# A change to a kernel

A Trainium2 kernel in raw Bass. Each change is traced through the code before it is run; then its result is given, and at the end why.

## The inputs

From the reference program:

~~~python
D_MODEL = 1024
BATCH = 1
SEQ = 1024
DEPTH = 1
DEC_BATCH = 8
DEC_SEQ = 8
PAST_LEN = 1024
PAGE_SIZE = 128
SB_HEADS = 8
SB_HEAD_DIM = 64
SB_WIDTH = SB_HEADS * SB_HEAD_DIM
Q_BLOCK = 128
SB_BIAS_INIT = -6.0
SSM_INNER = D_MODEL
SSM_HEAD_DIM = 64
SSM_HEADS = SSM_INNER // SSM_HEAD_DIM
SSM_GROUPS = 2
SSM_STATE = 128
CONV_WIDTH = 4
SSM_CHUNK = 128
CONV_DIM = SSM_INNER + 2 * SSM_GROUPS * SSM_STATE
PEER_HEADS = 8
PEER_KEYS = 128
PEER_EXPERTS = PEER_KEYS * PEER_KEYS
PEER_KEY_DIM = 256
PEER_TOPK = 16
PEER_TOKEN_BLOCK = 128
EPS = 1e-6
IN_SPLIT_SIZES = (SB_WIDTH, SB_WIDTH, SB_WIDTH, SSM_INNER, CONV_DIM, SSM_HEADS, D_MODEL, D_MODEL)
IN_PROJ_COLS = 3 * SB_WIDTH + SSM_INNER + CONV_DIM + SSM_HEADS + 2 * D_MODEL
kernel_name = 'hybrid_stickbreak_ssd_peer_decode_step'
~~~

The reference program's inputs, by name, type and shape:

~~~text
x_prompt: float32 [1, 1024, 1024]
x_sample: float32 [8, 8, 1024]
cache_k: float32 [1, 80, 128, 8, 64]
cache_v: float32 [1, 80, 128, 8, 64]
state_conv: float32 [1, 8, 3, 1536]
state_ssm: float32 [1, 8, 16, 64, 128]
page_table: int32 [8, 8]
c_prompt: float32 [1, 1024]
c_sample: float32 [8, 1024]
norm1_w: float32 [1, 1024]
norm2_w: float32 [1, 1024]
w_ada: float32 [1, 1024, 6144]
b_ada: float32 [1, 6144]
w_in: float32 [1, 1024, 6160]
sb_bias: float32 [1, 8]
conv_w: float32 [1, 4, 1536]
conv_b: float32 [1, 1536]
dt_bias: float32 [1, 16]
a_log: float32 [1, 16]
d_skip: float32 [1, 16]
ssm_norm_w: float32 [1, 1024]
w_br_attn: float32 [1, 512, 1024]
w_br_ssm: float32 [1, 1024, 1024]
w_out: float32 [1, 1024, 1024]
peer_w_query: float32 [1, 1024, 2048]
peer_keys1: float32 [1, 128, 128]
peer_keys2: float32 [1, 128, 128]
peer_u: float32 [1, 16384, 1024]
peer_v: float32 [1, 16384, 1024]
norm_f_w: float32 [1024]
~~~

## The kernel

This version passes the check below. Parts that the changes do not touch are left out, as marked.

~~~python
from contextlib import ExitStack, contextmanager
import numpy as np
import concourse.bass as bass
from concourse import mybir
ALU = mybir.AluOpType
ACT = mybir.ActivationFunctionType
AX = mybir.AxisListType
F32 = mybir.dt.float32
F16 = mybir.dt.float16
I32 = mybir.dt.int32
U32 = mybir.dt.uint32
P = 128
D = 1024
KC = D // P
# ... lines 15 to 21 left out
HEADS, HD = 8, 64
# ... lines 23 to 34 left out
EH, TOPK, NK = 8, 16, 128
GRP = 4
NGRP = NK // GRP
# ... lines 38 to 42 left out
FULL = EH * TOPK
BLOCKS = 2
NROWS = BLOCKS * FULL
# ... lines 46 to 48 left out
NFIRST = FEW * TOPK
NCAND = NFIRST + (TOPK - FEW) * FEW
NSUB = P // SUB
LEAD, FIRST, TURN, TAIL = 8, 16, 32, 8
# ... lines 53 to 60 stand in the diff
MOD_FIRST = 2 * KC
NMOD = 6 * KC
C_ONE, C_NEG, C_NTRI, C_TRI, C_STRICT, C_ID, C_IOTA, C_BTRI, C_BSTRICT, C_SEQ, C_PAIR, C_SIDE = (
    0, 128, 256, 384, 512, 640, 768, 896, 960, 1024, 1032, 1096)
# ... lines 65 to 69 left out
class Chain:
    def __init__(self, eng, sem, passed=None):
        self.eng, self.sem, self.passed, self.base, self.n = eng, sem, passed, 0, 0
# ... lines 73 to 84 left out
    def turns(self, i, count, per):
# ... lines 86 to 88 left out
        assert self.n == per, (self.n, per)
# ... lines 90 to 102 left out
    same = r // LS == q // LS
# ... lines 104 to 111 left out
def build(nc, a):
    with ExitStack() as top:
        taken = []
        def sem(name):
            taken.append(nc.alloc_semaphore(name=name))
            return taken[-1]
        def keep(name, shape, dt=F32):
            return top.enter_context(nc.sbuf_tensor(name, shape, dt))
        s = dict(
# ... lines 121 to 129 left out
            v_tops=keep("v_tops", [P, NK]),
# ... lines 131 to 153 left out
        s["row_v"], s["row_u"] = keep("row_v", [P, NROWS], U32), keep("row_u", [P, NROWS], U32)
        s["row_gate"], s["row_coef"] = keep("row_gate", [P, NROWS]), keep("row_coef", [P, NROWS])
# ... lines 156 to 158 left out
                nc.sbuf_tensor("onehot_space", [P, 7 * SUB * NK], F16) as s["onehots"], \
# ... lines 160 to 180 left out
class Norm:
    def __init__(self, nc, sem, name, src, squares, s, psum, chunks=KC, rstd=None, splits=SPLITS):
# ... lines 183 to 197 left out
    def roots(self, act):
        for i, (t0, n) in enumerate(self.splits):
# ... lines 200 to 219 left out
    def vector(self, dve):
        for i, (t0, n) in enumerate(self.splits):
            dve.wait_ge(self.rooted, i + 1)
            r = self.rstd[:, t0:t0 + n]
            dve.reciprocal(r, r).then_inc(self.scaled, 1)
        dve.wait_ge(self.scaled, len(self.splits))
# ... lines 226 to 252 left out
class Sweep:
    def __init__(self, nc, ctx, sem, name, tops, ring, spare=()):
        self.tops, self.ring = tops, ring
        fresh = ring - len(spare)
        own = ctx.enter_context(nc.sbuf_tensor(name + "_sweep", [P, fresh, KC * P], F32)) if fresh else None
        self.buf = list(spare) + [own[:, r, :] for r in range(fresh)]
        self.loaded = [sem(f"{name}_sweep_in{r}") for r in range(ring)]
        self.swept, self.passed = sem(name + "_swept"), sem(name + "_sweep_passed")
    def load(self, pool, n, src):
        if n >= self.ring:
            pool.wait_ge(self.swept, n - self.ring + 1)
        pool.dma_start(self.buf[n % self.ring], src).then_inc(self.loaded[n % self.ring], 16)
    def load_turn(self, eng, turn, per, k, src):
        if not isinstance(turn, int) or turn * per + k >= self.ring:
            eng.wait_ge(self.swept, turn * per + (k - self.ring + 1))
        eng.dma_start(self.buf[k % self.ring], src).then_inc(self.loaded[k % self.ring], 16)
    def wait_loaded(self, eng, turn, per, k):
        eng.wait_ge(self.loaded[k % self.ring], turn * (16 * per // self.ring) + 16 * (k // self.ring + 1))
    def vector(self, dve, turn, per, k, first=0):
        self.wait_loaded(dve, turn, per, k)
        dve.sem_inc(self.passed, 1)
        n = turn * per + (first + k)
        out = self.tops[:, n:n + 1] if isinstance(n, int) else self.tops[:, bass.ds(n, 1)]
        dve.tensor_reduce(out, self.buf[k % self.ring], AX.X, ALU.max, apply_absolute_value=True).then_inc(self.swept, 1)
class Turned:
# ... lines 278 to 280 left out
        self.rows = ctx.enter_context(nc.sbuf_tensor(name + "_rows", [P, 2, D], F32))
        self.turned, self.taken = sem(name + "_turned"), sem(name + "_turn_taken")
        self.stored = [sem(f"{name}_rows_out{r}") for r in range(2)]
    def load(self, pool, n, src):
        if n >= self.sweep.ring:
            pool.wait_ge(self.turned, (n - self.sweep.ring + 1) * self.FILLS)
        self.sweep.load(pool, n, src)
    def tensor(self, pe, turn, per, k, fill):
        at = k * self.FILLS + fill
# ... lines 290 to 293 left out
        src = self.sweep.buf[k % self.sweep.ring]
# ... lines 295 to 298 left out
    def scalar(self, act, turn, per, k, fill, first=0):
        at, slot = k * self.FILLS + fill, k % 2
# ... lines 301 to 305 left out
        if fill == self.FILLS - 1:
            act.wait_ge(self.taken, turn * (per * self.FILLS) + at + 1 + len(self.banks))
            n = turn * per + (first + k)
            to = self.a["u_rows"][n] if isinstance(n, int) else self.a["u_rows"][bass.ds(n, 1)].rearrange(
# ... lines 310 to 358 left out
def product(pe, bank, left, right, first, last):
    for x, parts in ((0, (0, 1)), (1, (0,))):
        for q, (t0, n) in enumerate(SPLITS):
# ... lines 362 to 369 left out
def ada_phase(nc, a, s, sem):
# ... lines 371 to 373 left out
    with ExitStack() as ctx:
        ring = ctx.enter_context(nc.sbuf_tensor("ada_ring", [P, MOD_FIRST, KC, P], F32))
        cond = ctx.enter_context(nc.sbuf_tensor("cond", [P, KC, N], F32))
        rows = ctx.enter_context(nc.sbuf_tensor("mod_rows", [N, MOD_FIRST, P], F32))
# ... lines 378 to 382 left out
        x_in = [sem(f"x_in{k}") for k in range(2)]
# ... lines 384 to 389 left out
        with nc.Block() as block:
            @block.sync
            def _(sp):
# ... lines 393 to 400 left out
                for k in range(KC):
                    sp.dma_start(s["x"][:, k, :], a["x"][:, k, :]).then_inc(x_in[k * 2 // KC], 16)
# ... lines 403 to 406 left out
            def _(act):
                act.wait_ge(small_in, 48)
                act.activation(cond_act[:, :, :], cond[:, :, :], ACT.Silu).then_inc(cond_ready, 1)
                norm.scalar(act, x_in)
# ... lines 411 to 446 left out
def project_phase(nc, a, s, sem):
    TURNS = NCH // RING
    with ExitStack() as ctx:
        def sb(name, shape):
            return ctx.enter_context(nc.sbuf_tensor(name, shape, F32))
        ring, w_in = s["w_in"], s["w_in_loaded"]
# ... lines 453 to 488 left out
        TAIL_SWEEPS = [V_TAIL * t // (TILES + 1) for t in range(TILES + 2)]
# ... lines 490 to 493 left out
        sweep = Sweep(nc, ctx, sem, "proj", s["u_tops"], 4, [s["rstd"][:, 0:KC * P]])
        v_sweep = Sweep(nc, ctx, sem, "proj_v", s["v_tops"], 4, sweep.buf)
        to_rows = Turned(nc, ctx, sem, "proj", a, s, sweep, [ps_v[:, :]])
        with nc.Block() as block:
            @block.gpsimd
            def _(pool):
                for n in range(SWEPT):
                    to_rows.load(pool, n, a["u"][n].rearrange("p k e -> p (k e)"))
                pool.wait_ge(sweep.swept, SWEPT)
                pool.wait_ge(to_rows.turned, SWEPT * Turned.FILLS)
                for n in range(V_TAIL):
                    at = V_STEPS + n
                    v_sweep.load(pool, n, a["v"][at // GRP, :, at % GRP, :])
            @block.sync
            def _(sp):
# ... lines 509 to 511 left out
                with sp.Fori(1, TURNS) as i:
# ... lines 513 to 534 left out
            def _(pe):
                def turn(i, last, swept=None):
                    for u in range(RING):
# ... lines 538 to 540 left out
                        for k in range(KC):
                            if isinstance(i, int) and u == 0:
# ... lines 543 to 546 left out
                            if swept is not None and k % 2 == 0:
                                to_rows.tensor(pe, swept, PASS, 2 * u + k // 4, k // 2 % 2)
# ... lines 549 to 555 left out
                with pe.Fori(1, CH_X // RING) as i:
                    turn(i, False, i)
                with pe.Fori(CH_X // RING, CH_G // RING) as i:
                    turn(i, False)
                with pe.Fori(CH_G // RING, TURNS - 1) as i:
                    turn(i, False, i - LATE_SWEEP)
                turn(TURNS - 1, True, TURNS - 1 - LATE_SWEEP)
                pe.wait_ge(wide_in, 48)
                pe.wait_ge(wv_split, KC // 2)
                pe.wait_ge(to_rows.taken, SWEPT * Turned.FILLS + 1)
# ... lines 566 to 578 left out
            def _(act):
# ... lines 580 to 595 left out
                def take(i, func, row0, dest, swept, last=False):
                    for u in range(RING):
                        b = u % 2
                        for f in range(2 * Turned.FILLS):
                            to_rows.scalar(act, swept, PASS, 2 * u + f // 2, f % 2)
# ... lines 601 to 607 left out
                        for j, (t0, n) in enumerate(SPLITS):
# ... lines 609 to 618 left out
                def lead_wv(x):
                    if x == 0:
                        act.wait_ge(w_split, TURNS * RING)
# ... lines 622 to 630 left out
                with act.Fori(CH_Z // RING, CH_X // RING) as i:
# ... lines 632 to 634 left out
                with act.Fori(CH_X // RING, CH_G // RING) as i:
                    act.wait_ge(unit_ready, i + 1)
                    for u in range(RING):
                        b = u % 2
                        for j, (t0, n) in enumerate(SPLITS):
# ... lines 640 to 656 left out
                with act.Fori(CH_G // RING, TURNS - 1) as i:
                    take(i, ACT.Sigmoid, 0, a["proj"], i - LATE_SWEEP)
                take(TURNS - 1, ACT.Sigmoid, 0, a["proj"], TURNS - 1 - LATE_SWEEP, True)
# ... lines 660 to 665 left out
                to_rows.end(act, SWEPT)
            @block.vector
            def _(dve):
# ... lines 669 to 681 left out
                def take_scales(i):
                    scales.take(dve, link.link, i)
                    if isinstance(i, int) and i == 0:
# ... lines 685 to 716 left out
                def passing(swept, *ks):
                    for k in ks:
                        sweep.vector(dve, swept, PASS, k)
                def turn(i, work=None, swept=None):
# ... lines 721 to 724 left out
                    if swept is not None:
                        passing(swept, 0, 1, 2, 3)
# ... lines 727 to 729 left out
                    if swept is not None:
                        passing(swept, 4, 5)
# ... lines 732 to 734 left out
                    if swept is not None:
                        passing(swept, 6)
                    split(i + 1, 2)
                    if swept is not None:
                        passing(swept, 7)
# ... lines 740 to 744 left out
                def set_unit(i):
                    dve.wait_ge(banks_free, i * (RING * NS) + 2 * NS)
                    if isinstance(i, int) and i == 0:
# ... lines 748 to 762 left out
                turn(0, swept=0)
                n = CH_X // RING - 1
                with dve.Fori(0, n) as i, link.turns(i, n, PER):
                    turn(i + 1, swept=i + 1)
# ... lines 767 to 769 left out
                with dve.Fori(0, n) as i, link.turns(i, n, PER + 6 * RING):
                    turn(i + CH_X // RING, lambda u: convolve(i * RING + u))
                n = TURNS - 1 - CH_G // RING
                with dve.Fori(0, n) as i, link.turns(i, n, PER):
                    turn(i + CH_G // RING, swept=i + CH_X // RING)
                set_unit(TURNS - 1)
                last = CH_X // RING + n
                assert SWEPT == (last + 1) * PASS
# ... lines 778 to 789 left out
                for t in range(TILES + 1):
# ... lines 791 to 794 left out
                    for k in range(TAIL_SWEEPS[t], TAIL_SWEEPS[t + 1]):
                        v_sweep.vector(dve, 0, PASS, k, V_STEPS)
# ... lines 797 to 799 left out
def attend_phase(nc, a, s, sem):
    with ExitStack() as ctx:
        def sb(name, shape):
            return ctx.enter_context(nc.sbuf_tensor(name, shape, F32))
# ... lines 804 to 873 left out
        V_PASS = V_STEPS // (HEADS // 2)
        v_sweep = Sweep(nc, ctx, sem, "attend_v", s["v_tops"], 4)
        V_LOAD_AT = {step: k for k, step in enumerate((*range(1, 9), *range(13, 21)))}
        V_SWEEP_AT = {step: k for k, step in enumerate((*range(3, 11), *range(16, 24)))}
        assert len(V_LOAD_AT) == len(V_SWEEP_AT) == V_PASS and V_PASS % GRP == 0
        def rounds(eng, body):
            for u in range(2):
                body(0, u)
            with eng.Fori(1, HEADS // 2) as i:
                for u in range(2):
                    body(i, u)
        with nc.Block() as block:
            @block.sync
            def _(sp):
                def load_pages(c, part):
                    for q in range(part * NSEQ // 2, (part + 1) * NSEQ // 2):
                        for j in range(NPAGE):
                            at = q * NPAGE + j
                            page = sp.value_load(pages[0:1, at:at + 1], min_val=0, max_val=POOL - 1)
                            part_of = slice(c, c + 1) if isinstance(c, int) else bass.ds(c, 1)
                            src = a["cache_k"][bass.ds(page, 1), :, part_of, :].rearrange("o p c k -> (o p) (c k)")
                            sp.dma_start(kp[:, q, j, :], src).then_inc(k_in[part], 16)
                def load(h, u):
                    row = h * HD if isinstance(h, int) else bass.ds(h * HD, HD)
                    rows = slice(row, row + HD) if isinstance(h, int) else row
                    sp.dma_start(q[:, u, :], q_rows[rows, 0:SEQ]).then_inc(qk_in[u], 16)
                    sp.dma_start(k[:, u, :], k_rows[rows, 0:SEQ]).then_inc(qk_in[u], 16)
# ... lines 901 to 910 left out
                with sp.Fori(1, HEADS // 2) as i:
# ... lines 912 to 915 left out
                    for u in range(2):
                        sp.wait_ge(pv_done, (i - 1) * (2 * NSTEP) + (u + 1) * NSTEP)
                        load(i * 2 + u, u)
# ... lines 919 to 925 left out
            def _(pool):
                def fetch(h, u):
                    cols = bass.ds(h * HD, HD) if not isinstance(h, int) else slice(h * HD, h * HD + HD)
                    pool.tensor_copy(v[:, u, :, :], s["v_tok"][:, 0:TILES, cols]).then_inc(v_ready, 1)
                def fetch_pages(c, part):
                    cols = slice(c * P, (c + 1) * P) if isinstance(c, int) else bass.ds(c * P, P)
# ... lines 932 to 948 left out
                with pool.Fori(1, HEADS // 2) as i:
# ... lines 950 to 1093 left out
            def _(dve):
# ... lines 1095 to 1141 left out
                def sample(i, u, n):
                    if isinstance(i, int) and u == 0:
                        new_part(n)
                    z = zp[:, :].rearrange("p (j r) -> p j r", r=P)
                    at = SLOTS_OF_FIRST if isinstance(i, int) else SLOTS
# ... lines 1147 to 1150 left out
                    if step == at["soften"]:
                        dve.wait_ge(s_logged, i + 1)
                        if isinstance(i, int):
                            dve.wait_ge(new_ready, 2)
                        heads = slice(2 * i, 2 * i + 2) if isinstance(i, int) else bass.ds(i * 2, 2)
# ... lines 1156 to 1166 left out
                def head(i, u):
                    base = i * (2 * NSTEP) + u * NSTEP
                    bias = bias_v[:, u:u + 1]
                    dve.tensor_copy(bias, s["par"][:, bass.ds(i * 2 + (u + W_SB), 1)] if not isinstance(i, int) else
# ... lines 1171 to 1212 left out
                    for n in range(NSTEP):
# ... lines 1214 to 1219 left out
                        if u * NSTEP + n in V_SWEEP_AT:
                            v_sweep.vector(dve, i, V_PASS, V_SWEEP_AT[u * NSTEP + n])
# ... lines 1222 to 1224 left out
                with dve.Fori(1, HEADS // 2) as i, link.turns(i - 1, HEADS // 2 - 1, per):
# ... lines 1226 to 1228 left out
            def _(act):
# ... lines 1230 to 1234 left out
                def keep_scores(i):
                    act.wait_ge(zp_done, i * 2 + 2)
                    at = slice(i, i + 1) if isinstance(i, int) else bass.ds(i, 1)
# ... lines 1238 to 1256 left out
                def take_past(i):
                    act.wait_ge(o_turned, i + 1)
                    at = slice(i, i + 1) if isinstance(i, int) else bass.ds(i, 1)
# ... lines 1260 to 1265 left out
                def sample(i, u, n):
                    first = isinstance(i, int) and u == 0
# ... lines 1268 to 1275 left out
                    at = SLOTS_OF_FIRST if isinstance(i, int) else SLOTS
# ... lines 1277 to 1285 left out
                def load_v(i, k):
                    g = i * (V_PASS // GRP) + k // GRP
                    src = a["v"][g, :, k % GRP, :] if isinstance(i, int) else a["v"][
                        bass.ds(g, 1), :, k % GRP, :].rearrange("o p d -> p (o d)")
                    v_sweep.load_turn(act, i, V_PASS, k, src)
                def head(i, u):
                    base = i * (2 * NSTEP) + u * NSTEP
                    bias = bias_a[:, u:u + 1]
                    act.copy(bias, s["par"][:, bass.ds(i * 2 + (u + W_SB), 1)] if not isinstance(i, int) else
# ... lines 1295 to 1328 left out
                    for half in range(2):
                        cols = slice(half * HALF, (half + 1) * HALF)
                        act.dma_start(a["o"][bass.ds(at, HD) if not isinstance(i, int) else slice(at, at + HD), cols],
# ... lines 1332 to 1334 left out
                rounds(act, head)
def ssd_phase(nc, a, s, sem):
    with ExitStack() as ctx:
        def sb(name, shape):
            return ctx.enter_context(nc.sbuf_tensor(name, shape, F32))
        def ps(name, cols):
            return ctx.enter_context(nc.psum_tensor(name, [P, cols], F32))
# ... lines 1342 to 1379 left out
        ring = sb("ada_rest", [P, RING, KC, P])
# ... lines 1381 to 1723 left out
def merge_phase(nc, a, s, sem):
    with ExitStack() as ctx:
        def sb(name, shape):
            return ctx.enter_context(nc.sbuf_tensor(name, shape, F32))
# ... lines 1728 to 1747 left out
                 for g in range(NG)]
        norm = Norm(nc, sem, "norm2", x, y, s, ps)
        PASS = 4
# ... lines 1751 to 1756 stand in the diff
            @block.gpsimd
# ... lines 1758 to 1765 stand in the diff
                sp.dma_start(o[:, :, :], a["o"].rearrange("(c p) t -> p c t", p=P)).then_inc(o_in, 16)
                def branch(m, u):
                    sp.dma_start(wa[:, u, :, :], a["w_attn"][m]).then_inc(br_in[u], 16)
# ... lines 1769 to 1774 left out
                with sp.Fori(1, KC // 2) as i:
# ... lines 1776 to 1781 left out
                with sp.Fori(1, KC // 2) as i:
# ... lines 1783 to 1786 left out
                sp.dma_start(a["x_mid"], x[:, :, :]).then_inc(x_out, 16)
                sp.wait_ge(x_out, 16)
            @block.tensor
            def _(pe):
# ... lines 1791 to 1795 left out
                with pe.Fori(0, KC // 2) as i:
                    for u in range(2):
                        pe.wait_ge(br_in[u], (i + 1) * 64)
                        for j, (t0, n) in enumerate(SPLITS):
# ... lines 1800 to 1806 left out
                        for j, (t0, n) in enumerate(SPLITS):
# ... lines 1808 to 1816 left out
                with pe.Fori(0, KC // 2) as i:
                    for u in range(2):
                        pe.wait_ge(out_in[u], (i + 1) * 16)
                        pe.wait_ge(mix_taken, i * 2 + u + 1)
                        for j, (t0, n) in enumerate(SPLITS):
# ... lines 1822 to 1829 left out
            def _(act):
# ... lines 1831 to 1835 left out
                with act.Fori(0, 2 * KC) as i:
                    for at in range(PASS * Turned.FILLS):
                        to_rows.scalar(act, i, PASS, at // Turned.FILLS, at % Turned.FILLS, SWEPT)
# ... lines 1839 to 1841 left out
                to_rows.end(act, SWEPT)
            @block.vector
            def _(dve):
                link = Chain(dve, chain)
                def passing(step, *ks):
                    for k in ks:
                        sweep.vector(dve, step, PASS, k, SWEPT)
# ... lines 1849 to 1858 left out
                with dve.Fori(0, KC // 2) as i:
                    for u in range(2):
                        dve.wait_ge(br_in[u], (i + 1) * 64)
                        for j, (t0, n) in enumerate(SPLITS):
                            passing(i * 2 + u, *((0, 1), (2,), (3,))[j])
                            dve.wait_ge(br_done, i * (2 * NS) + u * NS + j + 1)
                            hm = h[:, bass.ds(i * 2 + u, 1), t0:t0 + n].rearrange("p o t -> p (o t)")
                            dve.tensor_tensor(part[:, j, 0:n], ps[:, j, 0:n],
                                              gates[:, u, 0, t0:t0 + n], ALU.mult)
                            ins = dve.tensor_tensor(hm, ps[:, NS + j, 0:n], gates[:, u, 1, t0:t0 + n], ALU.mult)
# ... lines 1869 to 1874 stand in the diff
                        m = i * 2 + u
                        passing(i * 2 + (KC + u), *range(PASS))
                        dve.wait_ge(mix_done, i * (2 * NS) + (u + 1) * NS)
                        gate = s["mod"][:, bass.ds(m + 2 * KC, 1), :].rearrange("p o q -> p (o q)")
                        xm = x[:, bass.ds(m, 1), :].rearrange("p o t -> p (o t)")
                        src = [(t0, ps[:, u * NS + j, 0:min(n, SEQ - t0)]) for j, (t0, n) in enumerate(SPLITS)]
# ... lines 1881 to 1883 left out
                        for k in range(Q_PASS):
                            query_sweep.vector(dve, m, Q_PASS, k, NK)
                norm.vector(dve)
                modulated(dve, link, s, x, h, W_N2, 3 * KC, 4 * KC, h_scaled)
def query_phase(nc, a, s, sem):
    with ExitStack() as ctx:
        def sb(name, shape, dt=F32):
            return ctx.enter_context(nc.sbuf_tensor(name, shape, dt))
        K2, NT, RQ, WIDE = 2 * EH, TILES + 1, 4, 2
# ... lines 1893 to 1906 left out
        h_hi, h_split, chain = sem("h_hi"), sem("h_split"), sem("query_chain")
        wq_hi, wq_split = sem("wq_hi"), sem("wq_split")
        scales = Scales(nc, sb, sem, s, scale_ps)
        S_H, S_U, S_W = 0, 1, 2
# ... lines 1911 to 1918 stand in the diff
                for n in range(V_LATE):
                    at = NK - V_LATE + n
                    v_sweep.load(pool, n, a["v"][at // GRP, :, at % GRP, :])
            @block.sync
            def _(sp):
# ... lines 1924 to 1928 left out
                for c in range(K2):
                    if c + RQ < K2:
                        if c < WIDE:
                            sp.wait_ge(q_done, (c + 1) * NS)
                        else:
                            sp.wait_ge(wq_split, c - WIDE + 1)
# ... lines 1935 to 1938 left out
                for r in range(2):
                    sp.wait_ge(sc_out[r], 16 * K2 // 2)
            @block.tensor
            def _(pe):
                def queries(c, beside=None):
                    if c < WIDE:
                        pe.wait_ge(wq_in[c], 16)
                    else:
                        pe.wait_ge(h_split, KC)
                        pe.wait_ge(wq_split, c - WIDE + 1)
                    for q, (t0, n) in enumerate(SPLITS):
                        at = c * NS + q
                        pe.wait_ge(q_taken, at + 1)
                        for k in range(KC):
                            if c < WIDE:
# ... lines 1954 to 1961 left out
                def scores(c):
                    pe.wait_ge(q_taken, 4 + (c + 1) * NS)
                    for b, (t0, t1) in enumerate(BANK):
# ... lines 1965 to 1975 left out
                for c in range(2, K2):
                    queries(c, lambda: scores(c - 1))
                scores(K2 - 1)
            @block.scalar
            def _(act):
                def take(c):
                    if c >= 2:
                        act.wait_ge(sc_done, (c - 1) * 3)
                    for q, (t0, n) in enumerate(SPLITS):
                        at = c * NS + q
                        act.wait_ge(q_done, at + 1)
                        unit = units[:, Q_UNIT:Q_UNIT + 1] if c >= WIDE else 1.0
                        act.activation(qh[:, c % 2, t0:t0 + n], q_ps[:, at % 4, 0:n], ACT.Copy,
                                       scale=unit).then_inc(q_taken, 1)
                def lead_part(c):
                    act.wait_ge(wq_in[c % RQ], 16 * (c // RQ + 1))
                    if c >= WIDE + 2:
# ... lines 1993 to 2000 left out
                lead_part(WIDE)
                take(1)
                lead_part(WIDE + 1)
                for c in range(WIDE, K2):
                    take(c)
                    if c + 2 < K2:
                        lead_part(c + 2)
                    if c < WIDE + 2:
                        k = c - WIDE
# ... lines 2010 to 2013 left out
            def _(dve):
                link = Chain(dve, chain)
                def take(c):
                    if c >= 2:
                        dve.wait_ge(sc_out[c % 2], 16 * (c // 2))
                    for b, (t0, t1) in enumerate(BANK):
# ... lines 2020 to 2068 left out
                def rest_part(c):
                    dve.wait_ge(wq_hi, c - WIDE + 1)
# ... lines 2071 to 2077 left out
                rest_part(WIDE)
                take(0)
                rows_top(0)
                rest_part(WIDE + 1)
                for c in range(1, K2):
                    if WIDE < c < WIDE + 3:
                        k = c - WIDE - 1
                        dve.wait_ge(s["u_hi"], k + 1)
                        dve.scalar_tensor_tensor(u16[:, 1, k, :, :], u[:, k, :, :], units[:, U_SCALE:U_SCALE + 1],
                                                 u16[:, 0, k, :, :], ALU.mult, ALU.subtract).then_inc(s["u_split"], 1)
                    take(c)
# ... lines 2089 to 2097 stand in the diff
U_SCALE, DOT_UNIT, A_SCALE, A_UNIT, V_SCALE, V_UNIT, W_SCALE, Q_UNIT = range(8)
class Spot:
    def __init__(self, i, n):
        self.i, self.n = i, n
    def chunk(self, per=1, off=0, to=1):
        n = (self.n + off) // to * per
        return n if self.i is None else self.i * (TURN // to * per) + n
def dots_phase(nc, a, s, sem):
    with ExitStack() as ctx:
        def sb(name, shape, dt=F32):
            return ctx.enter_context(nc.sbuf_tensor(name, shape, dt))
        K2, HK = 2 * EH, EH * TOPK
        sc, rest_sc = (s["scores"][:, x * K2 * NK:(x + 1) * K2 * NK].rearrange("p (c n) -> p c n", n=NK)
                       for x in range(2))
        top_d = sb("top", [P, K2, TOPK])
        top_id = sb("top_i", [P, K2, TOPK], U32)
        top_f = sb("top_f", [P, K2, TOPK], F16)
# ... lines 2115 to 2119 left out
        hit = s["scores"][:, K2 * NK:].bitcast(F16).rearrange("p (e x j) -> p e x j", e=2, j=TOPK)
# ... lines 2121 to 2125 left out
        row_dot = sb("row_dot", [P, NROWS])
# ... lines 2127 to 2162 left out
        w_in, g_in = sem("first_w_in"), sem("first_g_in")
        v_hi, v_split, weighed, a_hi, a_split = (
# ... lines 2165 to 2169 left out
        TURNS = (NK - LEAD - FIRST - TAIL) // TURN
# ... lines 2171 to 2194 left out
        assert sum(ROWS_FIRST) + (DENSE - 1) * sum(ROWS_TURN) + sum(ROWS_TAIL) == NROWS, (
            sum(ROWS_FIRST), sum(ROWS_TURN), sum(ROWS_TAIL))
        with nc.Block() as block:
            @block.sync
            def _(sp):
# ... lines 2200 to 2212 left out
                with sp.Fori(0, TURNS) as i:
# ... lines 2214 to 2238 left out
            def _(pool):
                for n in range(NROWS):
# ... lines 2241 to 2248 left out
            def _(pe):
# ... lines 2250 to 2276 left out
                def dots(at, beside=None):
                    pe.wait_ge(u_split, at.chunk(off=1))
                    for q, (t0, n) in enumerate(DSPLITS):
# ... lines 2280 to 2292 left out
                for x in range(FIRST):
                    if x == 4:
                        scales.turn(pe, 0)
# ... lines 2296 to 2302 stand in the diff
                            def beside(q):
                                if x == 0 and q == 0:
                                    turn(t)
# ... lines 2306 to 2316 left out
            def _(act):
# ... lines 2318 to 2324 left out
                def gelu(at, beside=None):
# ... lines 2326 to 2328 left out
                    for q, (t0, n) in enumerate(DSPLITS):
# ... lines 2330 to 2364 left out
                def lead_a(j):
                    act.wait_ge(weighed, j + 1)
# ... lines 2367 to 2387 left out
                with act.Fori(0, TURNS) as i:
# ... lines 2389 to 2401 left out
                for x in range(TAIL):
# ... lines 2403 to 2418 left out
                    if x == TAIL - 2:
                        lead_v(1)
                        lead_v(GRP - 1)
                        act.wait_ge(row_dotted, NROWS)
                        act.activation(row_dot[:, :], row_dot[:, :], ACT.Gelu_apprx_tanh).then_inc(row_acted, 1)
            @block.vector
            def _(dve):
# ... lines 2426 to 2452 left out
                def select(t, piece):
# ... lines 2454 to 2456 left out
                    if piece == 0:
                        dve.wait_ge(sc_in, d * 16 + 16)
                        dve.sem_inc(passed, 1)
                        largest8(top, 0, sc, K2)
# ... lines 2461 to 2463 left out
                    if piece == 2:
                        places8(top_i, top, 0, sc, rest_sc, range(EH, K2))
                    if piece == 3:
# ... lines 2467 to 2469 left out
                        largest8(top, 8, rest_sc, K2)
                    if piece == 4:
                        apart()
                        places8(top_i, top, 8, rest_sc, None, range(K2))
# ... lines 2474 to 2490 left out
                    if piece == 10:
# ... lines 2492 to 2495 left out
                        for n, (by, op) in enumerate(((4, ALU.logical_shift_right), (15, ALU.bitwise_and),
# ... lines 2497 to 2581 left out
                rows = iter(range(NROWS))
# ... lines 2583 to 2585 left out
                def scale_v(piece):
                    if piece == 0:
                        link.link(dve.tensor_reduce(scales.tops[:, 0:1], s["v_tops"][:, :], AX.X, ALU.max))
# ... lines 2589 to 2638 left out
                def weigh(j):
# ... lines 2640 to 2643 left out
                    dve.tensor_tensor(x, x, by_block(group["g"][:, j, :]), ALU.mult).then_inc(weighed, 1)
# ... lines 2645 to 2659 left out
def sums_phase(nc, a, s, sem):
    with ExitStack() as ctx:
        def sb(name, shape, dt=F32):
            return ctx.enter_context(nc.sbuf_tensor(name, shape, dt))
# ... lines 2664 to 2683 left out
        g_in = sem("g_in")
        weighed, a_hi, a_split, v_hi, v_split = (
            sem("weighed"), sem("a_hi"), sem("a_split"), sem("v_hi"), sem("v_split"))
# ... lines 2687 to 2690 left out
        MOVED = PER - HELD
        WORKED = NGRP - 2
        big = [s["h"][:, :, TD + x * P:TD + (x + 1) * P] for x in range(BLOCKS)]
# ... lines 2694 to 2700 stand in the diff
            sem("y_final"), sem("y_out"), sem("dense_gated"), sem("rows_gated"))
        squares_added, rows_squared, rows_folded = sem("squares_added"), sem("rows_squared"), sem("rows_folded")
        squares = s["onehots"][:, 0:6 * TD].bitcast(F32).rearrange("p (r t) -> p r t", t=TD)
# ... lines 2704 to 2711 left out
        def x_of(k):
            return x_slots[k // 3][:, k % 3 * T:(k % 3 + 1) * T]
# ... lines 2714 to 2719 left out
        def rounds(eng, turn, first=0):
            for r in range(2 * first):
                turn(r, r % 2, r // 2)
            with eng.Fori(first, LOOPS) as i:
                for r in range(2):
                    turn(i * 2 + r, r, i)
            turn(LAST - 1, 0, LOOPS)
            turn(LAST, 1, LOOPS)
        with nc.Block() as block:
            @block.sync
            def _(sp):
                def load_v(g, r):
                    sp.dma_start(v[r][:, :, :], a["v"][g]).then_inc(v_in[r], 16)
                def load_w(g, r):
                    cols = slice(g * GRP, (g + 1) * GRP) if isinstance(g, int) else bass.ds(g * GRP, GRP)
                    sp.dma_start(w[r].rearrange("p b e t -> p b (e t)"),
                                 a["w"][:, :, cols, :].rearrange("b p e t -> p b (e t)")).then_inc(w_in[r], 16)
                def load_g(g):
                    cols = slice(g * GRP, (g + 1) * GRP) if isinstance(g, int) else bass.ds(g * GRP, GRP)
                    sp.dma_start(gl[:, :, :], a["g"][cols, :, :].rearrange("e p t -> p e t")).then_inc(g_in, 16)
# ... lines 2740 to 2745 stand in the diff
                    for k in range(KC):
                        if k == 0:
# ... lines 2748 to 2770 stand in the diff
                sp.wait_ge(y_out, 16 * KC)
            @block.tensor
            def _(pe):
# ... lines 2774 to 2784 left out
                def total(g, r, i):
                    pe.wait_ge(v_split, g * GRP + GRP)
                    pe.wait_ge(a_split, g * GRP + GRP)
                    for m in range(KC):
                        for q, (t0, n) in enumerate(DSPLITS):
# ... lines 2790 to 2792 left out
                            begins = not held(at) or isinstance(g, int) and g == 0
                            ends = not held(at) or isinstance(g, int) and g == LAST
# ... lines 2795 to 2800 left out
                            if isinstance(g, int) and g == LAST and m in (2, 3):
                                back(m * ND - 4 + q)
                pe.sem_inc(sum_done, PER)
                rounds(pe, total, 1)
# ... lines 2805 to 2812 left out
                for k in (0, *range(DVE_ADDS + 1, KC)):
# ... lines 2814 to 2817 left out
                    for q, (t0, n) in enumerate(DSPLITS):
# ... lines 2819 to 2823 left out
            def _(act):
# ... lines 2825 to 2827 left out
                def lead_a(g, r, j):
                    act.wait_ge(weighed, g * GRP + j + 1)
# ... lines 2830 to 2838 left out
                def turn(g, r, i):
                    if not isinstance(g, int) or g < LAST:
# ... lines 2841 to 2845 left out
                rounds(act, turn)
# ... lines 2847 to 2856 left out
                act.wait_ge(weighed, NGRP * GRP)
# ... lines 2858 to 2872 left out
            def _(dve):
                link = Chain(dve, chain)
                def weigh(g, r, i, js):
                    for j in js:
# ... lines 2877 to 2880 left out
                        dve.tensor_tensor(x, x, flat(gl[:, j, :]), ALU.mult).then_inc(weighed, 1)
# ... lines 2882 to 2892 left out
                def add(g, m):
                    for q, (t0, n) in enumerate(DSPLITS):
                        at = m * ND + q
                        if held(at) and g < LAST:
# ... lines 2897 to 2904 left out
                        ins.then_inc(held_taken if held(at) else sum_taken, 1)
                def add_row(n):
                    dve.wait_ge(row_in[n % RR], 16 * (n // RR + 1))
                    dve.wait_ge(row_added, n + 1)
# ... lines 2909 to 2918 stand in the diff
                        rest_v(n, o, range(GRP))
                    if m == KC // 2 + 2:
                        rest_a(n, o, range(GRP))
# ... lines 2922 to 2932 stand in the diff
                                add_row(x)
                        if more:
                            if m < 2:
                                weigh(n, o, k, (2 * m, 2 * m + 1))
# ... lines 2937 to 2941 left out
                        if g == LAST:
                            gated(m)
                            if m == ROWS_GATED:
                                gated_rows()
                            if 1 < m < 2 + DVE_ADDS:
# ... lines 2947 to 2953 stand in the diff
                    dve.scalar_tensor_tensor(to, to, s["mod"][:, 5 * KC + k, 0:1], x_of(k)[:, 0:TD], ALU.mult,
# ... lines 2955 to 2960 stand in the diff
                    for k in range(KC):
                        to = acc[:, k, TD:SEQ]
                        dve.scalar_tensor_tensor(to, to, s["mod"][:, 5 * KC + k, 0:1], x_of(k)[:, TD:SEQ],
                                                 ALU.mult, ALU.add)
                    link.wait(link.base + link.n)
                    for k in range(KC):
                        to = acc[:, k, SEQ:T]
                        ins = dve.tensor_tensor(to, to, x_of(k)[:, SEQ:T], ALU.add)
# ... lines 2969 to 2975 left out
                for done in (weighed, v_split, a_split):
# ... lines 2977 to 2987 left out
                    dve.scalar_tensor_tensor(x, x, s["par"][:, W_NF + k:W_NF + k + 1], s["rstd"][:, :], ALU.mult,
                                             ALU.mult).then_inc(y_ready, 1)
            @block.gpsimd
# ... lines 2991 to 2996 stand in the diff
                    pool.indirect_dma_start(
                        row[n % RR], None, a["v"].rearrange("g p j d -> (g p j) d"),
                        bass.IndirectOffsetOnAxis(s["row_v"][:, n:n + 1], axis=0)).then_inc(row_in[n % RR], 16)
                for n in range(NROWS):
                    fetch_row(n)
                pool.wait_ge(rows_squared, 1)
                for i, n in enumerate((4, 2)):
# ... lines 3004 to 3053 left out
SCRATCH = {"proj": (NCH, P, T), "o": (AW, T), "x_mid": (P, KC, T), "w": (NTB, P, NK, TB)}
# ... lines 3055 to 3080 left out
~~~

## The check

Each version is built for the chip and then run in the instruction-level simulator with its race detector on. The run must end, and the outputs must be finite and agree with the reference within bounds. A version can fail by a data race, a semaphore race, a deadlock, NaN or inf, wrong values, a read of memory that it has not written, or a refusal by the build. The simulator fills memory that was never written with NaN and refuses most reads of bytes that still belong to an earlier tile.

## Change 1, to the kernel above

~~~diff
--- before.py
+++ after.py
@@ -53,8 +53,9 @@
 HALF_TURN = TURN // 2
 SWEPT = NK // 2
 V_STEPS = SWEPT
-V_TAIL = 22
-V_LATE = NK - V_STEPS - V_TAIL
+V_TAIL = 20
+V_MERGE = 16
+V_LATE = NK - V_STEPS - V_TAIL - V_MERGE
 CH_Q, CH_K, CH_Z, CH_X, CH_G = 0, 4, 8, 16, 28
 NCH = 44
 RING = 4
@@ -1751,6 +1752,8 @@
         sweep = Sweep(nc, ctx, sem, "merge", s["u_tops"], PASS)
         Q_PASS = 2
         query_sweep = Sweep(nc, ctx, sem, "merge_query", s["u_tops"], Q_PASS)
+        v_sweep = Sweep(nc, ctx, sem, "merge_v", s["v_tops"], Q_PASS, query_sweep.buf)
+        assert V_MERGE == Q_PASS * KC
         turn_ps = ctx.enter_context(nc.psum_tensor("merge_turn_ps", [P, 2, 512], F32))
         to_rows = Turned(nc, ctx, sem, "merge", a, s, sweep, [turn_ps[:, b, :] for b in range(2)])
         with nc.Block() as block:
@@ -1758,8 +1761,13 @@
             def _(pool):
                 for n in range(SWEPT):
                     to_rows.load(pool, n, a["u"][SWEPT + n].rearrange("p k e -> p (k e)"))
+                    if n < SWEPT // 2 and n % 2 == 1:
+                        at = V_STEPS + V_TAIL + n // 2
+                        v_sweep.load(pool, n // 2, a["v"][at // GRP, :, at % GRP, :])
                     if n >= SWEPT // 2 and n % 2 == 1:
                         c = (n - SWEPT // 2) // 2
+                        if c == 0:
+                            pool.wait_ge(v_sweep.swept, V_MERGE)
                         query_sweep.load(pool, c, a["w_query"][c].rearrange("p k e -> p (k e)"))
             @block.sync
             def _(sp):
@@ -1869,6 +1877,8 @@
                             ins.then_inc(banks_taken, 1)
                             dve.wait_ge(banks_taken, i * (2 * NS) + u * NS + j + 1 + NS)
                             dve.tensor_tensor(hm, hm, part[:, j, 0:n], ALU.add).then_inc(br_taken, 1)
+                        for k in range(Q_PASS):
+                            v_sweep.vector(dve, i * 2 + u, Q_PASS, k, V_STEPS + V_TAIL)
                 dve.wait_ge(x_back, 16)
                 with dve.Fori(0, KC // 2) as i, link.turns(i, KC // 2, 2):
                     for u in range(2):
@@ -1911,8 +1921,8 @@
         h, h16, u, u16, units = s["h"], s["h16"], s["u"], s["u16"], s["units"]
         BANK = ((0, 4), (4, 8), (8, 9))
         v_sweep = Sweep(nc, ctx, sem, "query_v", s["v_tops"], 2)
-        V_FROM, V_STEPS_Q = 2, 11
-        V_AT = [V_LATE * c // V_STEPS_Q for c in range(V_STEPS_Q + 1)]
+        V_PASS = V_LATE // (K2 - WIDE)
+        assert V_LATE == V_PASS * (K2 - WIDE)
         with nc.Block() as block:
             @block.gpsimd
             def _(pool):
@@ -2089,9 +2099,8 @@
                     if WIDE + 2 <= c + 3 < K2:
                         rest_part(c + 3)
                     rows_top(c)
-                    if V_FROM <= c < V_FROM + V_STEPS_Q:
-                        for k in range(V_AT[c - V_FROM], V_AT[c - V_FROM + 1]):
-                            v_sweep.vector(dve, 0, 2, k, NK - V_LATE)
+                    for k in range(V_PASS if WIDE <= c + 1 < K2 else 0):
+                        v_sweep.vector(dve, 0, 2, (c + 1 - WIDE) * V_PASS + k, NK - V_LATE)
 GATE_UP = 4096.0
 LOW = -3.0e38
 A_BITS = 28
@@ -2296,7 +2305,7 @@
                     if x == 6:
                         scales.spread_out(pe, 0)
                     dots(first(x))
-                with pe.Fori(0, TURNS) as i:
+                for i in range(TURNS):
                     for y in range(2):
                         for x in range(HALF_TURN):
                             t = i * 2 + y
@@ -2694,7 +2703,8 @@
         BACKS = BLOCKS * 2
         LAST = NGRP - 1
         LOOPS = (NGRP - 2) // 2
-        x_in = sem("x_in2")
+        x_in, x_late_in = sem("x_in2"), sem("x_late_in")
+        X_LATE = 6
         ROWS_GATED = 3
         DVE_ADDS = 5
         y_ready, y_out, dense_gated, rows_gated = (
@@ -2740,6 +2750,8 @@
                 sp.sem_inc(w_in[0], 16)
                 for r in range(2):
                     sp.wait_ge(s["g_out"][r], 16 * NK // 2)
+                sp.wait_ge(weighed, GRP)
+                load_g(1)
                 load_w(1, 1)
                 load_v(1, 1)
                 def load_x():
@@ -2748,23 +2760,26 @@
                             sp.wait_ge(v_split, LAST * GRP)
                         if k == 3:
                             sp.wait_ge(a_split, LAST * GRP)
-                        if k == 6:
+                        if k == X_LATE:
                             sp.wait_ge(row_added, 1 + NROWS)
-                        sp.dma_start(x_of(k), a["x_mid"][:, k, :]).then_inc(x_in, 16)
+                        sp.dma_start(x_of(k), a["x_mid"][:, k, :]).then_inc(x_in if k < X_LATE else x_late_in, 16)
                 def turn(g, r, i):
                     if isinstance(g, int) and g == LAST:
                         return
-                    sp.wait_ge(weighed, g * GRP + GRP)
-                    load_g(g + 1)
+                    if isinstance(g, int) and g == 0:
+                        sp.wait_ge(weighed, 2 * GRP)
+                    else:
+                        sp.wait_ge(weighed, g * GRP + GRP)
+                        load_g(g + 1)
                     if isinstance(g, int) and g == LAST - 1:
                         load_x()
-                    if isinstance(g, int):
+                    if isinstance(g, int) and g >= LAST - 1:
                         return
                     sp.wait_ge(v_split, g * GRP + GRP)
                     load_v(g + 2, r)
                     sp.wait_ge(a_split, g * GRP + GRP)
                     load_w(g + 2, r)
-                rounds(sp, turn)
+                rounds(sp, turn, 1)
                 for k in range(KC):
                     sp.wait_ge(y_ready, k + 1)
                     sp.dma_start(a["y_out"][:, k, :], acc[:, k, :]).then_inc(y_out, 16)
@@ -2909,10 +2924,7 @@
                     to, x = big[n // FULL], row[n % RR].rearrange("p (k d) -> p k d", d=P)
                     dve.scalar_tensor_tensor(to, x, s["row_coef"][:, n:n + 1], to, ALU.mult,
                                              ALU.add).then_inc(row_added, 1)
-                def first_turn(m, rows, n, o, k):
-                    for at, x in enumerate(rows):
-                        if 2 + at * (KC - 2) // len(rows) == m:
-                            add_row(x)
+                def first_turn(m, n, o, k):
                     if m == KC // 2:
                         weigh(n, o, k, range(GRP))
                     if m == KC // 2 + 1:
@@ -2922,11 +2934,11 @@
                 def turn(g, r, i):
                     more = g < LAST
                     n, o, k = g + 1, 1 - r, i + r
-                    rows = range(NROWS * g // WORKED, NROWS * (g + 1) // WORKED) if g < WORKED else ()
+                    rows = range(NROWS * (g - 1) // WORKED, NROWS * g // WORKED) if 0 < g <= WORKED else ()
                     for m in range(KC):
                         if g == 0:
                             add(g, m)
-                            first_turn(m, rows, n, o, k)
+                            first_turn(m, n, o, k)
                             continue
                         for at, x in enumerate(rows):
                             if at * KC // len(rows) == m:
@@ -2947,7 +2959,9 @@
                                 add_squares(m - 1)
                 def gated(k):
                     if k == 0:
-                        dve.wait_ge(x_in, 16 * KC)
+                        dve.wait_ge(x_in, 16 * X_LATE)
+                    if k == X_LATE:
+                        dve.wait_ge(x_late_in, 16 * (KC - X_LATE))
                     dve.wait_ge(held_taken, (k + 1) // 2)
                     dve.wait_ge(sum_taken, BANKS + LAST * MOVED + (k + 1) * ND - (k + 1) // 2)
                     to = acc[:, k, 0:TD]
@@ -2955,6 +2969,7 @@
                                              ALU.add).then_inc(dense_gated, 1)
                 def gated_rows():
                     dve.wait_ge(back_taken, BACKS)
+                    dve.wait_ge(x_late_in, 16 * (KC - X_LATE))
                     own = acc[:, :, SEQ:T].rearrange("p k (q l) -> p k q l", l=LS)
                     gate = s["mod"][:, 5 * KC:6 * KC, 1:].unsqueeze(3).to_broadcast([P, KC, NSEQ, LS])
                     link.mark(dve.tensor_tensor(own, own, gate, ALU.mult))
@@ -2991,6 +3006,7 @@
             def _(pool):
                 for r in range(2):
                     pool.wait_ge(s["g_out"][r], 16 * NK // 2)
+                pool.wait_ge(weighed, 2 * GRP)
                 def fetch_row(n):
                     if n >= RR:
                         pool.wait_ge(row_added, n - RR + 1 + 1)
~~~

### Trace

1. The hunks in order.
- Constants: V_TAIL becomes 20, V_MERGE is 16, V_LATE is reformed.
- Merge: a second sweep `merge_v` over `query_sweep.buf`; pool gains v loads and one wait; DVE gains two reductions per branch step, into `s["v_tops"]`.
- Query: the late v sweeps are spread as V_PASS per `c`.
- Dots: the PE loop over TURNS becomes a Python loop.
- Sums: `x_in` is split in two; `load_g(1)` moves ahead of the rounds; sync runs `rounds(sp, turn, 1)`; row additions shift from g=0..29 to g=1..30; pool waits on `weighed` before fetching rows.

2. Column coverage of `v_tops`. V_LATE = 128-64-20-16 = 28. Attend covers 0..63. In project, `TAIL_SWEEPS` runs from 0 to 20*9/9 = 20, giving 64..83. Merge uses `V_STEPS + V_TAIL` = 84 plus turn*2+k, with turn 0..7, giving 84..99. Query uses first = 100 and indices 0..27, giving 100..127. The pool rows match: project 64+n, merge 84+n//2, query 100+n. All 128 columns are written once, before dots reduces `v_tops[:, :]`.

3. Merge asserts and shapes. Q_PASS*KC = 2*8 = 16 = V_MERGE. The ring is 2 and `spare` has 2 buffers, so `fresh` is 0 and `own` is None; the list comprehension is then empty, and no SBUF is added. A buffer is [P, 1024], and `a["v"][g, :, j, :]` gives 128 by 1024. VectorE reduces SBUF to SBUF, which is legal.

4. Could the merge v load overwrite a buffer still being read? Load n waits `swept >= n - 1` for n >= 2, so load 2 waits for sweep 0 and load 15 for sweep 13, the previous user of slot 1. DVE waits `turn*(16*2//2) + 16*(k//2+1)`: turn 0 needs 16, turn 7 needs 128 per slot, and each slot gets 8 loads of 16. The next increment of a slot is issued only after its previous reader finished, so no wait is met by a mixture of loads.

5. Could query loads meet v data in the shared buffers? At n=33, c=0, pool waits `v_sweep.swept >= 16`, the total. Query loads c=0 and c=1 have no ring wait of their own but follow that line on the same queue. The buffers are free at that point.

6. Could the pool waits deadlock? Step m of DVE consumes u loads 4m..4m+3 and v loads 2m, 2m+1. Those v loads are issued at n=4m+1 and 4m+3. Load 2m needs v swept 2m-1 and load 2m+1 needs 2m; both come from step m-1. The u loads need sweeps and turns of four loads before, also step m-1. For m=0 nothing waits. For m=4, v loads 8 and 9 need swept 7 and 8, and step 3 leaves 8. At n=33 the wait for 16 needs step 7, whose u loads end at 31 and whose v loads are 14 and 15, all issued. PE's turning lines in merge are left out; DVE's and ACT's four per step give no sign of running two loads past 31 before step 7 ends. The wait resolves.

7. DVE neighbours. The added reductions follow the addition that increments `br_taken`. They read only sweep buffers and write `v_tops` columns nobody else touches. That loop has no `link.turns`, and `Sweep.vector` uses its own semaphores, so no chain count changes.

8. Query. K2 - WIDE = 14, V_PASS = 28//14 = 2, and 2*14 = 28. The condition `WIDE <= c+1 < 16` admits c=1..14: c=1 gives indices 0,1; c=7 gives 12,13; c=14 gives 26,27. Pool issues 28 loads, each waiting on the sweep before last. V_FROM and V_AT vanish together with their printed use.

9. Dots. TURNS = (128-8-16-8)/32 = 3. With an integer i, `Spot.chunk` computes `self.i * (...) + n`, plain integers, and i=0 is not None, so it is not confused with the first part. `t` runs 0..5, as it did inside the loop. `beside` closes over x and t, but is passed to `dots` in the same trip, so late binding does no harm if it is called there. The body of PE `turn(t)` is left out; an integer branch there cannot be checked.

10. Sums, sync start. Does `sp.wait_ge(weighed, GRP)` before `load_w(1, 1)` starve something? The DVE line `for done in (weighed, v_split, a_split):` precedes its turns and appears to preset group 0 (its body is left out). The old turn(0) made the same wait for 4 before `load_g(1)`, and no weighing of group 1 can be needed for 4, group 0 being counted. `load_g(1)` stands after the `g_out` waits, so `a["g"]` is complete.

11. Sync rounds by hand. With first=1: turns 0 and 1 are integers, Fori(1,15) gives g=2..29, then 30 and 31.
- g=0 waits weighed 8, then v_split 4, load_v(2,0), a_split 4, load_w(2,0). Weighed 8 comes from `first_turn` at m=4, whose g(1) and w(1) are already issued; adds m=0..4 depend on PE's group 0.
- g=1 waits 8, loads g(2), then v(3) and w(3).
- g=2 waits 12, loads g(3).
- g=30 waits 124, loads g(31), calls `load_x`, returns by `g >= LAST - 1`.
- g=31 returns.
Each g group is loaded once, in the old order, and the early integers no longer return.

12. Rows. WORKED is 30, NROWS 256. At g=1 the range is 0..7, at g=15 it is 119..127, at g=30 it ends at 256; the whole is covered. Does pool's `weighed >= 8` block rows needed earlier? g=0 now adds none, and weighed reaches 8 inside g=0. `fetch_row` keeps its `row_added` wait and `add_row` its `row_in` wait.

13. End of rows against `load_x`. `row_added >= 257` is now met at the end of g=30. DVE in g=30 waits for nothing from x; its sums come from PE group 30. `back` in PE runs at g=31, after that work can finish. Then x chunks 6 and 7 land under `x_late_in`, with 32 as its total.

14. Readers of x. `gated(0)` waits x_in 96, exactly the six DMAs k=0..5. `gated_rows` at m=3 reads all eight x chunks and now waits x_late 32 itself. `gated(6)` and `gated(7)` follow the same wait. Without the line in `gated_rows` chunks 6 and 7 would race; it is present. The Trainium skill's DMA page says only the full increment proves the data landed; both waits are for full totals.

15. Semaphore growth is four in merge and one in sums; the release lines are left out, and no total can be formed.

16. Weighing: no fault follows from the printed lines. The riskiest new access is `gated_rows` reading x chunks 6 and 7, closed by its own `x_late_in` wait; next is the buffer sharing in merge, closed by the wait for V_MERGE. What remains is the unseen PE `turn` body. The forecast is a pass.

Verdict before the run: it passes the check (chance of passing: 84 in 100).

### Result

The version passed the check. It also gave the right result on a Trainium2 chip.

## Why change 1 passed

A near version failed with a data race:

~~~text
RaceCondition: Single-core race (core 0)
WRITE(onehot_space) without proper synchronization with prior op WRITE(onehot_space) that updates g_in to 16, but this WRITE only waited on g_in >= 0 since its last clear or decrement (1 increments before that are not counted). Both are SDMA packets (numbered per (queue, engine) ring, over the whole run, in the order their producers registered them): prior is packets on HWDGE queue of SP (qSPDynamicHW) engines 0,1,2,3,4,5,6,7,8,9,10,11,12,13,14,15 (#589 on engine 0); current is packets on HWDGE queue of SP (qSPDynamicHW) engines 0,1,2,3,4,5,6,7,8,9,10,11,12,13,14,15 (#592 on engine 0): same ri [cut]
[cut]
~~~

From that version to this one:

~~~diff
--- before.py
+++ after.py
@@ -2774,5 +2774,5 @@
                     if isinstance(g, int) and g == LAST - 1:
                         load_x()
-                    if isinstance(g, int):
+                    if isinstance(g, int) and g >= LAST - 1:
                         return
                     sp.wait_ge(v_split, g * GRP + GRP)
@@ -2780,5 +2780,5 @@
                     sp.wait_ge(a_split, g * GRP + GRP)
                     load_w(g + 2, r)
-                rounds(sp, turn)
+                rounds(sp, turn, 1)
                 for k in range(KC):
                     sp.wait_ge(y_ready, k + 1)
~~~

The place most easily broken is the moved `load_g(1)`. It now stands before the rounds, so turn 0 must not issue it again. That skip sits under `isinstance(g, int) and g == 0`, which works only if turn 0 gets a Python integer. `rounds(sp, turn, 1)` provides this: with `first` 1, turns 0 and 1 are plain calls and the loop covers g = 2 to 29. The narrowed `g >= LAST - 1` return then lets those two turns still load v and w.

The near version called `rounds(sp, turn)`. Turn 0 came from `eng.Fori(0, LOOPS)`, g was not an int, and the else branch waited for `weighed` 4, already met, and issued `load_g(1)` again into `gl`. The message fits: two SP writes of `onehot_space`, the prior one raising `g_in` to 16, the second having waited on `g_in` >= 0. Packets #589 and #592 likely bracket `load_w(1, 1)` and `load_v(1, 1)`; the message does not name the calls.

The deciding rule comes from the message and a skill page: two DMAs on one queue that write the same bytes are not ordered by that queue, so the second write needs a wait that follows the first's completion. Here the next load into `gl`, `load_g(2)`, waits for `weighed` 8, which needs group 1 weighed.

The trace in hindsight. Step 11 decided it: it ran `first` = 1 by hand and found "Each g group is loaded once". It never asked what a register g would do at turn 0, and step 16 ranked the x chunks as riskiest instead.

Step 11 is false in "the early integers no longer return": before the change only turns 30 and 31 were integers, since turns 0 and 1 came from `Fori(0, LOOPS)`. Step 8 is false in "28 loads, each waiting": loads 0 and 1 skip the wait, so 26 of 28 wait.

Steps 6, 9 and 10 rested on left-out lines: PE's turning in merge, PE's `turn` body and the DVE preset. The pass settles those doubts for the simulator, and the right result on the chip agrees.

To carry over. When a load is moved ahead of a loop and its old place is skipped by a test for a Python integer index, check that the loop helper really passes an integer on that trip; otherwise the load is issued twice into one buffer with no completion wait between.
